# A change to a kernel

A Trainium2 kernel in raw Bass. Each change is traced through the code before it is run; then its result is given, and at the end why.

## The inputs

From the reference program:

~~~python
D_MODEL = 1024
BATCH = 1
SEQ = 1024
DEPTH = 2
H_DN = 4
DK_DN = 128
DV_DN = 128
DN_CONV = 4
DN_CHUNK = 64
H_FOX = 4
D_FOX = 128
D_DIFF = 64
H_DIFF = D_MODEL // (2 * D_DIFF)
ROPE_THETA = 10000.0
Q_BLOCK = 128
D_FF = 128 * ((8 * D_MODEL // 3 + 127) // 128)
FFN_CONV = 3
EPS = 1e-6
N_EVEN = (DEPTH + 1) // 2
N_ODD = DEPTH // 2
DN_QKV = H_DN * (2 * DK_DN + DV_DN)
EV_SIZES = (DN_QKV, H_DN * DV_DN, H_DN, H_DN, H_FOX * D_FOX, H_FOX * D_FOX, H_FOX * D_FOX, H_FOX)
EV_IN = DN_QKV + H_DN * DV_DN + 2 * H_DN + 3 * H_FOX * D_FOX + H_FOX
OD_IN = 3 * D_MODEL
kernel_name = 'hybrid_deltanet_fox_diffattn_convffn'
_drawn_inputs = setup_inputs
def setup_inputs(seed: int = 0) -> dict:
    key = jax.random.key(seed)
    ks = jax.random.split(key, 20)
    f32 = jnp.float32
    nrm = lambda kk, shape, scale: jax.random.normal(kk, shape, f32) * scale
    dt = jnp.exp(jax.random.uniform(ks[5], (N_EVEN, H_DN), f32, math.log(1e-3), math.log(1e-1)))
    return {
        'x': nrm(ks[0], (BATCH, SEQ, D_MODEL), 1.0),
        'ev_norm_w': 1.0 + nrm(ks[1], (N_EVEN, D_MODEL), 0.02),
        'ev_w_in': nrm(ks[2], (N_EVEN, D_MODEL, EV_IN), D_MODEL ** -0.5),
        'dn_conv_w': nrm(ks[3], (N_EVEN, DN_CONV, DN_QKV), DN_CONV ** -0.5),
        'dn_a_log': jnp.log(jax.random.uniform(ks[4], (N_EVEN, H_DN), f32, 1.0, 16.0)),
        'dn_dt_bias': dt + jnp.log(-jnp.expm1(-dt)),
        'dn_norm_w': 1.0 + nrm(ks[6], (N_EVEN, DV_DN), 0.02),
        'fox_f_bias': 2.0 + nrm(ks[7], (N_EVEN, H_FOX), 0.5),
        'ev_w_out': nrm(ks[8], (N_EVEN, D_MODEL, D_MODEL), D_MODEL ** -0.5),
        'od_norm_w': 1.0 + nrm(ks[9], (N_ODD, D_MODEL), 0.02),
        'od_w_in': nrm(ks[10], (N_ODD, D_MODEL, OD_IN), D_MODEL ** -0.5),
        'diff_lambda': nrm(ks[11], (N_ODD, 4, D_DIFF), 0.1),
        'diff_subln_w': 1.0 + nrm(ks[12], (N_ODD, 2 * D_DIFF), 0.02),
        'od_w_out': nrm(ks[13], (N_ODD, D_MODEL, D_MODEL), D_MODEL ** -0.5),
        'ffn_norm_w': 1.0 + nrm(ks[14], (DEPTH, D_MODEL), 0.02),
        'ffn_w_up': nrm(ks[15], (DEPTH, D_MODEL, 2 * D_FF), D_MODEL ** -0.5),
        'ffn_conv_w': nrm(ks[16], (DEPTH, FFN_CONV, D_FF), FFN_CONV ** -0.5),
        'ffn_conv_b': nrm(ks[17], (DEPTH, D_FF), 0.02),
        'ffn_w_down': nrm(ks[18], (DEPTH, D_FF, D_MODEL), D_FF ** -0.5),
        'final_norm_w': 1.0 + nrm(ks[19], (D_MODEL,), 0.02),
    }
def setup_inputs(seed=0):
    import zlib
    import numpy as np
    out = dict(_drawn_inputs(seed))
    spreads = {}
    factors = {'dn_norm_w': 5.028,
     'od_norm_w': 3.233,
     'diff_subln_w': 6.279,
     'ffn_norm_w': 2.696,
     'ffn_conv_b': 4.001,
     'final_norm_w': 2.837}
    for name, (base, spread) in spreads.items():
        noise = np.random.default_rng([zlib.crc32(name.encode()), seed]).standard_normal(out[name].shape)
        drawn = base * np.exp(spread * noise) if base else spread * noise
        out[name] = __import__('jax').numpy.asarray(drawn.astype(out[name].dtype))
    for name, factor in factors.items():
        out[name] = (out[name] * factor).astype(out[name].dtype)
    return out
~~~

## The kernel

This version passes the check below. Parts that the changes do not touch are left out, as marked.

~~~python
from contextlib import ExitStack
import numpy as np
import concourse.bass as bass
from concourse import mybir
F32, F32R, BF16 = mybir.dt.float32, mybir.dt.float32r, mybir.dt.bfloat16
ALU, ACT, AX = mybir.AluOpType, mybir.ActivationFunctionType, mybir.AxisListType
P = 128
D = 1024
S = 1024
KT = D // P
NT = S // P
HALF = 512
H_DN, H_FOX, H_DIFF = 4, 4, 8
DH = 64
# ... lines 15 to 18 left out
EPS = 1e-6
# ... lines 20 to 32 left out
assert N_BLOCKS % RING == 0
C_NORM = 0
C_DNCONV = C_NORM + 5 * KT
C_FFN = C_DNCONV + 12 * 4
C_DNW = C_FFN + 2 * FT * 4
C_SUBLN = C_DNW + 1
C_LAM = C_SUBLN + 1
C_ROW = C_LAM + 4 * DH
N_COLS = C_ROW + 3
R_BETA, R_G, R_F, R_TAIL = 0, 32, 64, 96
LEVELS = 6
SHARE = (25, 19, 16, 14, 13, 13, 13, 13, 18)
assert sum(SHARE) == 144
HALVES_DONE = [[j for j in range(6) if sum(SHARE[:n]) < 24 * (j + 1) <= sum(SHARE[:n + 1])] for n in range(9)]
assert all(len(x) < 2 for x in HALVES_DONE)
V_ROUNDS = (0, 2)
BESIDE = 3
PAUSES = dict(normed=26, turned=4, gated=4, paired=20, level_0=4,
              levels=((5, 7), (5, 7), (5, 7), (5, 7), (5, 5)), uw=4, state=((4, 6), (4, 10)))
assert (sum(n for n in PAUSES.values() if isinstance(n, int)) + sum(map(sum, PAUSES["levels"]))
        + sum(map(sum, PAUSES["state"]))) == 48 * BESIDE
KEPT = H_DN + 3 * H_FOX
assert (KEPT - 1) % BESIDE == 0
BUSY_TILES = (KEPT - 1) // BESIDE
rounds = lambda tile: 2 + tile + max(0, tile - 4) if tile else 1
class Chain:
    def __init__(self, engine, sem):
        self.engine, self.sem, self.start, self.n = engine, sem, 0, 0
    def __call__(self, instruction):
        instruction.then_inc(self.sem, 1)
        self.n += 1
        self.engine.wait_ge(self.sem, self.start + self.n)
    def enter(self, i, per, first=0):
        self.outer, self.per = self.start + self.n, per
        self.start, self.n = i * per + (self.outer - first * per), 0
    def leave(self, count):
        assert self.n == self.per, f"{self.engine}: {self.n} links in the body, not {self.per}"
        self.start, self.n = self.outer + count * self.per, 0
def build(nc, t, debug=None):
    with ExitStack() as ctx:
        sb = lambda name, shape, dt=F32: ctx.enter_context(nc.sbuf_tensor(name, shape, dt))
        X = sb("X", [P, KT, S])
        HNH = sb("HNH", [P, KT, S], F32R)
        HNL = sb("HNL", [P, KT, S], F32R)
        WRAW = sb("WRAW", [P, RING, D])
        WH = sb("WH", [P, RING, D], F32R)
        WL = sb("WL", [P, RING, D], F32R)
        ident = sb("ident", [P, P])
        ones = sb("ones", [P, P])
# ... lines 82 to 88 stand in the diff
            with ExitStack() as own:
                return {n: own.enter_context(nc.sbuf_tensor(n, s, d)) for n, (s, d) in shapes.items()}
        even = ExitStack()
        CHL = even.enter_context(nc.sbuf_tensor("CHL", [P, S], F32R))
        PJ = even.enter_context(nc.sbuf_tensor("PJ", [P, 2, HALF], F32))
        row = ([P, S], F32)
        row_r = ([P, S], F32R)
        dnp = stage(dn_conv=([P, 2, S], F32), dn_out=([P, 2, S], F32), lg=row, lg_a=row, lg_b=row, rst=row)
        four = ([P, 4, P], F32)
        dn = stage(
            SC=row, TE=([P, NT, P], F32), TKN=([P, NT, P], F32), GLB=([P, 4, 16], F32), SELG=([P, 4, P], F32),
            LM=([P, LEVELS, P], F32), MI=([P, P], F32), te=([P, P], F32), tkn=([P, P], F32), glt=([P, 4, 2], F32),
            qs=four, ks=four, vs=four, sq=four, kn=four, kb=four, qn=four, qg=four, kbg=four, kd=four, vb=four,
            knT=four, kbqT=([P, 4, 2, P], F32), qgT=four, dec=four, QKT=four, LT=four, u=four, wT=four, vn=four,
            St=four,
        )
        att = dict(
            rawq=row, rawk=row, rawv=row, QH=row_r, QL=row_r, KH=row_r, KL=row_r,
            VHL=([P, NT, 2, P], F32R), PTH=([P, NT, P], F32R), PTL=([P, NT, P], F32R),
            e0=([P, 2, S], F32), ot=([P, P], F32), sums=([P, 2, 2], F32), nmax=([P, 2], F32), rinv=([P, 4], F32),
        )
        fox = stage(**{f"f_{k}": v for k, v in att.items()}, SELC=([P, 4, P], F32), selc=([P, P], F32R))
        even.close()
        dif = stage(**{f"d_{k}": v for k, v in att.items()}, e1=row, xs=row, cosT=row, sinT=row,
                    dsc=([P, 8], F32))
        ost = stage(xt=([P, 2, S], F32))
        ffn = stage(
            HH=([P, 4, S], F32R), HL=([P, 4, S], F32R), cv=([P, 2, S], F32), hb=([P, S], F32), fp=([P, 2, 4], F32),
            sqb=([P, 2, S], F32), acc=row, rt=row,
        )
        sqb, acc, rt = ffn["sqb"], ffn["acc"], ffn["rt"]
        cv = ffn["cv"]
        ps = ctx.enter_context(nc.psum_tensor("ps", [P, 8, HALF], F32))
        bank = lambda b, n=1: ps[:, b:b + n, :].rearrange("p b c -> p (b c)")
        names = (
            "diagonal spread consts_in x_in rst_in spilled w_split w_split_hi blocks_freed first_half small_consts "
            "sq_done sq_added sum_ready root_ready hn_scaled hn_hi hn_ready out_scaled out_sent out_w "
            "kept_written z_in pe_chain pool_chain act_chain dve_chain stage_end "
            "conv_start conv_taps dn_silu rows_in rows_y rows_abs rows_l rows_scan rows_turned rows_kept "
            "rows_tail glb_ready te_ready chl_ready "
            "dn_loaded dn_staged dn_turn1 dn_square dn_ss dn_root dn_scale dn_turn2 dn_evac2 dn_pair dn_dec dn_exp dn_mask "
            "dn_x1t dn_x1 dn_lts dn_y dn_yc dn_p dn_xc dn_uw dn_uc dn_wc dn_ws dn_vn dn_o dn_s dn_sc dn_osq dn_oss "
            "dn_ort dn_on dn_ot dn_ow z_silu z_done "
            "o_hi o_split x_back xt_free out_added "
            "gate_mid gate_taps silu_done gated hid_hi hid_lo params_in down_ready down_added "
        ).split()
        sem = {n: ctx.enter_context(nc.semaphore(n)) for n in names}
        w_loaded = [ctx.enter_context(nc.semaphore(f"w_loaded{i}")) for i in range(RING)]
        kept_stored = [ctx.enter_context(nc.semaphore(f"kept_stored{i}")) for i in range(2)]
        x_part = [ctx.enter_context(nc.semaphore(f"x_part{i}")) for i in range(KT // 2)]
        dn_stored = [ctx.enter_context(nc.semaphore(f"dn_stored{i}")) for i in range(2)]
        for kind in "fd":
            for n in ("raw_written swapped_q swapped_k roped qk_hi qk_lo turned turn_hi turn_lo scored max_ready exped raw_in o_summed "
                      "combined pv_done squared ss_ready rootd o_scaled o_turned o_written sel_ready").split():
                sem[f"{kind}_{n}"] = ctx.enter_context(nc.semaphore(f"{kind}_{n}"))
# ... lines 144 to 200 left out
        def _(pool):
            def split(b, slot, turn):
                pool.wait_ge(w_loaded[slot], turn * 16 + 16)
                pool.tensor_tensor(WH[:, slot, :], WRAW[:, slot, :], ones[:, 0:1].to_broadcast([P, D]), ALU.mult).then_inc(
# ... lines 205 to 220 left out
            def rope(h, which):
# ... lines 222 to 225 left out
                pool.tensor_tensor(raw[:, :], raw[:, :], dif["xs"][:, :], ALU.add).then_inc(s["d_roped"], 1)
# ... lines 227 to 246 left out
        def stage_end(eng, n, wait=True):
# ... lines 248 to 251 left out
        def _(pe):
            def split_product(out, wh, wl, xh, xl, first, last):
                pe.matmul(out, wh, xh, start=first, stop=False)
                pe.matmul(out, wh, xl, start=False, stop=False)
                return pe.matmul(out, wl, xh, start=False, stop=last)
# ... lines 257 to 277 left out
            def norm(n):
                pe.wait_ge(s["sq_added"], 8 * n + 8)
                for tt in range(NT):
                    mm = pe.matmul(bank(6)[:, tt:tt + 1], acc[:, tt * P:tt * P + P], ones[:, 0:1], start=True, stop=True)
                mm.then_inc(s["sum_ready"], 1)
                pe.wait_ge(s["diagonal"], n + 1)
# ... lines 284 to 418 left out
            with pe.Fori(BUSY_TILES, NT) as i:
# ... lines 420 to 422 left out
            def attention(kind, buf, maps, heads, b0, halves_before):
# ... lines 424 to 496 left out
                def head(h, nxt):
                    m = 0
                    for tt in range(NT + 1):
                        n = SHARE[tt] if nxt is not None and kind == "d" else 0
                        if tt < NT:
# ... lines 502 to 506 left out
                        a, b = (n * 2 // 5, n * 4 // 5) if 0 < tt < NT else (n // 2, n)
# ... lines 508 to 510 left out
                        if tt == 0 and not (isinstance(h, int) and h == 0):
                            turn_o(h - 1, NT - 1)
# ... lines 513 to 529 left out
                turn_o(heads - 1, NT - 1)
# ... lines 531 to 546 left out
                    start = isinstance(n, int) and n == 0
                    if start:
                        project_arriving(norm_n, pos)
                    for j in range(1 if start else 0, 2):
                        tile = 2 * n + (2 * GROUPS * layer + j)
                        for part, read, bk in ((0, "gate_taps", 0), (1, "gated", 2)):
                            pe.wait_ge(s[read], tile)
                            for half in range(2):
                                project(pos + (2 * j + part), (b0 + off + 2 * j + part) % RING, half, bank(bk + half))
                def down(n, pos, off, par):
                    pe.wait_ge(s["w_split"], pos + 2)
                    pe.wait_ge(s["hid_lo"], 2 * n + (2 * GROUPS * layer + 2))
                    for m in range(KT):
                        g = 8 * n + (8 * GROUPS * layer + m)
                        pe.wait_ge(s["down_added"], g + 1)
                        for half in range(2):
                            for j in range(2):
                                slot = (b0 + off + j) % RING
                                cs, ts = slice(m * P, m * P + P), slice(half * HALF, half * HALF + HALF)
                                mm = split_product(bank(4 + 2 * (m % 2) + half), WH[:, slot, cs], WL[:, slot, cs],
                                                   ffn["HH"][:, 2 * par + j, ts], ffn["HL"][:, 2 * par + j, ts],
                                                   j == 0, j == 1)
                        if m < KT - 1:
                            mm.then_inc(s["down_ready"], 1)
                        else:
                            mm.then_inc(s["blocks_freed"], 2)
                up(0, b0, 0)
                with pe.Fori(0, (GROUPS - 1) // 2) as i:
                    for q in range(2):
                        up(2 * i + (1 + q), 12 * i + (b0 + 4 + 6 * q), 4 + 6 * q)
                        down(2 * i + q, 12 * i + (b0 + 8 + 6 * q), 8 + 6 * q, q)
                down(GROUPS - 1, b0 + 6 * GROUPS - 2, 6 * GROUPS - 2, (GROUPS - 1) % 2)
            attention("f", fox, 1, H_FOX, B_FOX, 0)
            stage_end(pe, 4)
            out_projection(B_EVOUT, 0)
            stage_end(pe, 5)
            norm(1)
            feed_forward(0, B_FFN0, 1)
            stage_end(pe, 6)
            norm(2)
            stage_end(pe, 7, wait=False)
            attention("d", dif, 2, H_DIFF, B_DIFF, 0)
            stage_end(pe, 8)
            out_projection(B_ODOUT, 8)
            stage_end(pe, 9)
            norm(3)
            feed_forward(1, B_FFN1, 3)
            stage_end(pe, 10)
            norm(4)
# ... lines 596 to 610 stand in the diff
                        act.activation(HNH[:, k, :], sqb[:, k % 2, :], ACT.Copy, scale=col(C_NORM + KT * n + k)).then_inc(
                            s["hn_hi"], 1)
                else:
                    for k in range(KT):
                        act.wait_ge(s["out_scaled"], k + 1)
                        act.activation(X[:, k, :], X[:, k, :], ACT.Copy, scale=col(C_NORM + KT * n + k)).then_inc(
                            s["out_w"], 1)
                        act.wait_ge(s["out_w"], k + 1)
                        act.dma_start(t["out"][k * P:(k + 1) * P, :], X[:, k, :]).then_inc(s["out_sent"], 16)
                    act.wait_ge(s["out_sent"], 16 * KT)
            act.dma_start(ident[:, :], t["ident"]).then_inc(s["x_in"], 16)
            act.dma_start(dn["SC"][:, 0:P], t["mask"]).then_inc(s["x_in"], 16)
            act.dma_start(cols[:, :], t["cols"]).then_inc(s["consts_in"], 16)
            for part in range(KT // 2):
                act.dma_start(X[:, 2 * part:2 * part + 2, :],
                              t["xT"][2 * part * P:(2 * part + 2) * P, :].rearrange("(k p) n -> p k n", p=P)).then_inc(
                    x_part[part], 16)
            act.dma_start(dnp["rst"][:, :], t["rst"]).then_inc(s["rst_in"], 16)
            for k in range(KT):
                if k % 2 == 0:
                    act.wait_ge(x_part[k // 2], 16)
                square(0, k)
# ... lines 633 to 638 stand in the diff
            for n in range(1, 13):
                act.wait_ge(s["blocks_freed"], n + 1)
                if n >= 3:
                    act.wait_ge(s["dn_silu"], n - 2)
                act.activation(dnp["dn_conv"][:, n % 2, :], bank(2 * (n % 2), 2), ACT.Copy,
                               scale=col(C_DNCONV + 4 * (n - 1) + 3)).then_inc(s["conv_start"], 1)
                act.wait_ge(s["conv_taps"], n + 1)
                if n >= 3:
                    act.wait_ge(dn_stored[n % 2], 16 * ((n - 1) // 2))
                act.activation(dnp["dn_out"][:, n % 2, :], dnp["dn_conv"][:, n % 2, :], ACT.Silu).then_inc(s["dn_silu"], 1)
                act.wait_ge(s["dn_silu"], n)
                act.dma_start(t["qkv"][n - 1, :, :], dnp["dn_out"][:, n % 2, :]).then_inc(dn_stored[n % 2], 16)
            def keep(e, half, bk):
                act.wait_ge(s["first_half"] if half == 0 else s["blocks_freed"], e + (B_Z + 1))
                if not (isinstance(e, int) and e == 0):
                    act.wait_ge(kept_stored[half], 16 * e)
                act.activation(PJ[:, half, :], bank(bk), ACT.Copy).then_inc(s["kept_written"], 1)
            act.wait_ge(s["rows_y"], 1)
            link(act.activation(dnp["lg_a"][:, :], dnp["lg"][:, :], ACT.Abs))
            link(act.activation(dnp["lg_a"][:, :], dnp["lg_a"][:, :], ACT.Exp, scale=-1.0))
            act.activation(dnp["lg_a"][:, :], dnp["lg_a"][:, :], ACT.Ln, bias=ones[:, 0:1]).then_inc(s["rows_l"], 1)
            act.activation(small[:, 0:1], col(C_ROW + 2), ACT.Exp).then_inc(s["rows_l"], 1)
            keep(0, 0, 2)
            keep(0, 1, 3)
            act.wait_ge(s["rows_scan"], 2)
            for q in range(2):
                act.wait_ge(dn_stored[q], 16 * 6)
            act.dma_start(dn["SELG"][:, :, :], t["selg"]).then_inc(s["rows_in"], 16)
            act.dma_start(dn["LM"][:, :, :], t["lm"]).then_inc(s["rows_in"], 16)
            act.dma_start(dn["MI"][:, :], t["mi"]).then_inc(s["rows_in"], 16)
            act.wait_ge(s["rows_in"], 48)
            for r in range(2):
                act.wait_ge(s["rows_turned"], r + 1)
                act.activation(dn["TKN"][:, 4 * r:4 * r + 4, :].rearrange("p t c -> p (t c)"), bank(4), ACT.Copy,
                               scale=-1.0).then_inc(s["rows_kept"], 1)
            act.wait_ge(s["rows_kept"], 2)
            act.activation(dn["TE"][:, :, :].rearrange("p t c -> p (t c)"),
                           dn["TKN"][:, :, :].rearrange("p t c -> p (t c)"), ACT.Exp, scale=-1.0).then_inc(s["te_ready"], 1)
            act.wait_ge(s["rows_turned"], 3)
            act.activation(dn["GLB"][:, :, :].rearrange("p h c -> p (h c)"), bank(5)[:, 0:64], ACT.Exp).then_inc(
                s["te_ready"], 1)
            stage_end(act, 1)
            d = dn
            flat = lambda a: a[:, :, :].rearrange("p h c -> p (h c)")
            def load_tile(i):
                qkv = t["qkv"].rearrange("(a h) p n -> a p h n", a=3)
                for a, n in enumerate(("qs", "ks", "vs")):
                    act.dma_start(d[n][:, :, :], qkv[a, :, :, bass.ts(i, P)]).then_inc(s["dn_loaded"], 16)
            def token_tile(i, busy, last=False):
                def beside(j):
                    if busy:
                        keep(BESIDE * i + (1 + j // 2), j % 2, j % 2)
                act.wait_ge(s["dn_turn1"], i + 1)
                act.activation(flat(d["u"]), bank(2), ACT.Square).then_inc(s["dn_square"], 1)
                act.activation(flat(d["wT"]), bank(3), ACT.Square).then_inc(s["dn_square"], 1)
                act.wait_ge(s["dn_ss"], i + 1)
                link(act.activation(small[:, 16:24], small[:, 8:16], ACT.Ln, bias=epsc[:, :]))
                act.activation(small[:, 16:24], small[:, 16:24], ACT.Exp, scale=-0.5).then_inc(s["dn_root"], 1)
                for n, (dst, bk) in enumerate(((d["knT"][:, :, :], 5), (d["kbqT"][:, :, 0, :], 6),
                                               (d["kbqT"][:, :, 1, :], 7), (d["qgT"][:, :, :], 2))):
                    act.wait_ge(s["dn_turn2"], 4 * i + n + 1)
                    act.activation(dst, bank(bk).rearrange("p (h c) -> p h c", h=4), ACT.Copy).then_inc(s["dn_evac2"], 1)
                beside(0)
                act.wait_ge(s["dn_dec"], i + 1)
                act.activation(flat(d["dec"]), flat(d["dec"]), ACT.Exp).then_inc(s["dn_exp"], 1)
                beside(1)
                for lv in range(1, LEVELS):
                    act.wait_ge(s["dn_y"], (LEVELS - 1) * i + lv)
                    act.activation(flat(d["sq"]), bank(7), ACT.Copy).then_inc(s["dn_yc"], 1)
                    if lv in (2, 4):
                        beside(1 + lv // 2)
                act.wait_ge(s["dn_uw"], 2 * i + 2)
                act.activation(flat(d["wT"]), bank(4), ACT.Copy).then_inc(s["dn_wc"], 1)
                if not last:
                    load_tile(i + 1)
                beside(4)
                act.wait_ge(s["dn_o"], 2 * i + 2)
                act.activation(flat(d["sq"]), bank(7), ACT.Square).then_inc(s["dn_osq"], 1)
                act.wait_ge(s["dn_oss"], i + 1)
# ... lines 718 to 723 stand in the diff
            load_tile(0)
            act.preload_act_table_set(exp_ln)
            with act.Fori(0, BUSY_TILES) as i:
                link.enter(i, 2)
                token_tile(i, True)
            link.leave(BUSY_TILES)
            with act.Fori(BUSY_TILES, NT - 1) as i:
                link.enter(i, 2, BUSY_TILES)
                token_tile(i, False)
            link.leave(NT - 1 - BUSY_TILES)
            token_tile(NT - 1, False, last=True)
            stage_end(act, 2)
# ... lines 736 to 741 stand in the diff
                g = lambda n: buf[f"{kind}_{n}"]
                scale = DH ** -0.5 if kind == "d" else P ** -0.5
                def evacuate(hp, j):
                    if j % 2 == 0:
                        act.wait_ge(s["first_half"], 3 * hp + (half0 + j // 2 + 1))
                    else:
                        act.wait_ge(s["blocks_freed"], 3 * hp + (b0 + j // 2 + 1))
                    dst = g(("rawq", "rawk", "rawv")[j // 2])[:, (j % 2) * HALF:(j % 2 + 1) * HALF]
                    b = j if isinstance(hp, int) and hp == 0 and j < 4 else j % 2
                    act.activation(dst, bank(b), ACT.Copy, scale=scale if j < 2 else 1.0).then_inc(
                        z("raw_written"), 1)
                def qk_high(h, which):
                    name, raw = ("QH", "rawq") if which == 0 else ("KH", "rawk")
                    if which == 0 and kind == "d":
                        act.wait_ge(z("roped"), 2 * h + 2)
                    elif which == 0:
                        act.wait_ge(z("raw_in"), 48 * h + 48)
                    act.activation(g(name)[:, :], g(raw)[:, :], ACT.Copy,
                                   scale=scale if kind == "f" and which == 0 else 1.0).then_inc(z("qk_hi"), 1)
                def o_root(h, tt):
                    if kind == "d":
                        act.wait_ge(z("o_summed"), 8 * h + tt + 1)
                        act.activation(bank(7)[:, 3 * P:4 * P], g("ot")[:, :], ACT.Square,
                                       accum_out=buf["dsc"][:, 0:1]).then_inc(z("squared"), 1)
                        act.wait_ge(z("squared"), 8 * h + tt + 1)
                        link(act.activation(buf["dsc"][:, 2:3], buf["dsc"][:, 0:1], ACT.Ln, scale=1.0 / P,
                                            bias=epsc[:, :]))
                        act.activation(buf["dsc"][:, 2:3], buf["dsc"][:, 2:3], ACT.Exp, scale=-0.5).then_inc(
                            z("rootd"), 1)
                def o_write(h, tt):
                    act.wait_ge(z("o_turned"), 8 * h + tt + 1)
                    act.activation(X[:, o_tile + h, tt * P:(tt + 1) * P], bank(7)[:, 2 * P:3 * P], ACT.Copy,
                                   scale=small[:, 40:41] if kind == "d" else 1.0).then_inc(z("o_written"), 1)
                def turned_high(h, tt, r):
                    act.wait_ge(z("turned"), 14 * h + (rounds(tt) + r + 1))
                    if r == 0 and tt:
                        act.wait_ge(z("pv_done"), 8 * h + tt)
                    c = min(4, tt + 1 - 4 * r)
                    act.activation(g("PTH")[:, 4 * r:4 * r + c, :],
                                   bank(6)[:, 0:c * P].rearrange("p (j c) -> p j c", j=c), ACT.Copy).then_inc(
                        z("turn_hi"), 1)
                def exponent(h, tt, m):
                    n = P * (tt + 1)
                    if m == 0 and tt >= 2:
                        act.wait_ge(z("turned"), 14 * h + rounds(tt - 1))
                    act.wait_ge(z("max_ready"), (8 * h + tt) * maps + m + 1)
                    act.activation(g("e0")[:, tt % 2, 0:n] if m == 0 else buf["e1"][:, 0:n], bank(2 + 2 * m, 2)[:, 0:n],
                                   ACT.Exp, bias=g("nmax")[:, m:m + 1],
                                   accum_out=g("sums")[:, tt % 2, m:m + 1]).then_inc(z("exped"), 1)
# ... lines 791 to 794 left out
                def head(h, nxt):
                    for tt in range(NT + 1):
                        if tt >= 2:
                            o_root(h, tt - 2)
                        elif tt == 0 and not (isinstance(h, int) and h == 0):
                            o_root(h - 1, NT - 1)
# ... lines 801 to 806 left out
                        elif tt == 0 and not (isinstance(h, int) and h == 0):
                            o_write(h - 1, NT - 1)
                        if tt < NT:
                            exponent(h, tt, 0)
                        if tt > 4:
                            turned_high(h, tt - 1, 1)
                        if tt < NT and maps == 2:
                            exponent(h, tt, 1)
                        if tt == 1:
                            v_high(h, 1)
                        if nxt is not None:
                            if tt == 0 and kind == "d":
                                act.wait_ge(z("qk_lo"), 2 * h + 2)
                            for j in HALVES_DONE[tt] if kind == "d" else ():
                                evacuate(nxt, j)
                            if tt == NT - 1:
                                qk_high(nxt, 0)
                                qk_high(nxt, 1)
                for j in range(6) if kind == "d" else ():
                    evacuate(0, j)
                act.preload_act_table_set(exp_ln)
                qk_high(0, 0)
                qk_high(0, 1)
                head(0, 1)
                with act.Fori(1, heads - 1) as h:
                    link.enter(h, links, 1)
                    head(h, h + 1)
                link.leave(heads - 2)
                head(heads - 1, None)
                o_root(heads - 1, NT - 1)
                o_write(heads - 1, NT - 1)
            def out_projection(x_src, first, norm_n):
                for k in range(KT):
                    act.activation(HNH[:, k, :], X[:, k, :], ACT.Copy).then_inc(s["o_hi"], 1)
                for m in range(KT):
                    if m >= 2:
                        act.wait_ge(s["out_added"], first + m - 1)
                    act.dma_start(ost["xt"][:, m % 2, :], x_src[m * P:(m + 1) * P, :]).then_inc(s["x_back"], 16)
                    act.wait_ge(s["x_back"], 16 * (first + m + 1))
                    if m >= 2:
                        square(norm_n, m - 2)
                for k in range(KT - 2, KT):
                    act.wait_ge(s["out_added"], first + k + 1)
                    square(norm_n, k)
            def feed_forward(layer, b0):
                def tile(n, j, pos, par):
                    g = 2 * n + (2 * GROUPS * layer + j)
                    act.wait_ge(s["blocks_freed"], pos + (2 * j + 1))
                    act.wait_ge(s["params_in"], n + (GROUPS * layer + 1))
                    if not (isinstance(n, int) and n == 0 and j == 0 and layer == 0):
                        act.wait_ge(s["gated"], g)
                    act.activation(cv[:, j, :], bank(0, 2), ACT.Identity, scale=ffn["fp"][:, j, 2:3],
                                   bias=ffn["fp"][:, j, 3:4]).then_inc(s["gate_mid"], 1)
                    act.wait_ge(s["gate_taps"], g + 1)
# ... lines 861 to 866 stand in the diff
                    for q in range(2):
                        for j in range(2):
                            tile(2 * i + (1 + q), j, 12 * i + (b0 + 4 + 6 * q), (1 + q) % 2)
                for k in range(KT):
                    act.wait_ge(s["down_added"], 8 * GROUPS * layer + 8 * (GROUPS - 1) + k + 3)
                    square(2 * layer + 2, k)
            act.dma_start(fox["SELC"][:, :, :], t["selc"]).then_inc(s["rows_in"], 16)
            attention("f", fox, 1, H_FOX, B_FOX, B_FOX, 4, 0)
            stage_end(act, 4)
            out_projection(t["xT"], 0, 1)
            stage_end(act, 5)
            norm(1)
            feed_forward(0, B_FFN0)
            stage_end(act, 6)
            act.dma_start(t["spill"].rearrange("(k p) n -> p k n", p=P), X[:, :, :]).then_inc(s["spilled"], 16)
            norm(2)
            act.wait_ge(s["spilled"], 16)
            stage_end(act, 7)
            act.dma_start(dif["cosT"][:, :], t["cosT"]).then_inc(s["spilled"], 16)
            act.dma_start(dif["sinT"][:, :], t["sinT"]).then_inc(s["spilled"], 16)
            act.wait_ge(s["spilled"], 48)
            act.wait_ge(s["rows_scan"], 4)
            act.activation(small[:, 44:46], small[:, 42:44], ACT.Exp).then_inc(s["rows_l"], 1)
            attention("d", dif, 2, H_DIFF, B_DIFF, B_DIFF - FT, 0, NT)
            stage_end(act, 8)
            out_projection(t["spill"], 8, 3)
            stage_end(act, 9)
            norm(3)
            feed_forward(1, B_FFN1)
            stage_end(act, 10)
            norm(4)
        @block.vector
        def _(dve):
            link = Chain(dve, s["dve_chain"])
            def add_square(n, k):
                dve.wait_ge(s["sq_done"], 8 * n + k + 1)
                if k == 0:
                    op = dve.tensor_copy(acc[:, :], sqb[:, 0, :])
                else:
                    dve.wait_ge(s["sq_added"], 8 * n + k)
# ... lines 907 to 916 stand in the diff
                        if k >= 2:
                            dve.wait_ge(s["hn_ready"], 8 * n + k - 1)
                        dve.tensor_tensor(sqb[:, k % 2, :], X[:, k, :], bank(6, 2), ALU.mult).then_inc(s["hn_scaled"], 1)
                    scaled(0)
                    for k in range(KT):
                        if k + 1 < KT:
                            scaled(k + 1)
                        dve.wait_ge(s["hn_hi"], 8 * n + k + 1)
                        dve.scalar_tensor_tensor(out=HNL[:, k, :], in0=sqb[:, k % 2, :], scalar=col(C_NORM + KT * n + k),
                                                 in1=HNH[:, k, :], op0=ALU.mult, op1=ALU.subtract).then_inc(
                            s["hn_ready"], 1)
                else:
                    for k in range(KT):
                        dve.tensor_tensor(X[:, k, :], X[:, k, :], bank(6, 2), ALU.mult).then_inc(s["out_scaled"], 1)
            link(dve.memset(ones[:, :], 1.0))
            link(dve.memset(epsc[:, :], EPS))
            link(dve.memset(small[:, :], 0.0))
            dve.memset(small[:, 1:2], 0.0).then_inc(s["down_added"], 2)
            dve.wait_ge(s["consts_in"], 16)
            dve.wait_ge(s["x_in"], 32)
            link(dve.tensor_copy(identb[:, :], ident[:, :]))
            dve.tensor_copy(maskb[:, :], dn["SC"][:, 0:P]).then_inc(s["small_consts"], 1)
            for k in range(KT):
                add_square(0, k)
            dve.wait_ge(s["rst_in"], 16)
            norm(0)
            for n in range(1, 13):
                dve.wait_ge(s["conv_start"], n)
                buf, src = dnp["dn_conv"][:, n % 2, :], bank(2 * (n % 2), 2)
                for back in range(1, 4):
                    op = dve.scalar_tensor_tensor(out=buf[:, back:S], in0=src[:, 0:S - back],
                                                  scalar=col(C_DNCONV + 4 * (n - 1) + 3 - back), in1=buf[:, back:S],
                                                  op0=ALU.mult, op1=ALU.add)
                    if back < 3:
                        link(op)
                    else:
                        op.then_inc(s["conv_taps"], 1)
            dve.wait_ge(s["conv_taps"], 13)
            lg, la, lb = dnp["lg"], dnp["lg_a"], dnp["lg_b"]
            dve.tensor_scalar(lg[:, :], lg[:, :], col(C_ROW + 1), col(C_ROW), ALU.add, ALU.mult).then_inc(s["rows_y"], 1)
            dve.wait_ge(s["rows_l"], 2)
            link(dve.scalar_tensor_tensor(out=lb[:, :], in0=lg[:, :], scalar=0.0, in1=la[:, :], op0=ALU.max, op1=ALU.add))
            link(dve.tensor_scalar(lb[:, :], lb[:, :], small[:, 0:1], -1.0, ALU.mult, ALU.mult))
            SC = dn["SC"]
            dve.tensor_tensor_scan(lg[:, :], dnp["rst"][:, :], lb[:, :], 0.0, ALU.mult, ALU.add).then_inc(s["rows_scan"], 1)
            dve.wait_ge(s["rows_scan"], 1)
            link(dve.tensor_copy(la[:, :], lg[:, :]))
            g_rows = la[R_G:R_G + 32, :].rearrange("p (n c) -> p n c", c=CHUNK)
            link(dve.tensor_tensor(
                la[R_TAIL:R_TAIL + 32, :].rearrange("p (n c) -> p n c", c=CHUNK),
                g_rows[:, :, CHUNK - 1:CHUNK].to_broadcast([32, S // CHUNK, CHUNK]), g_rows, ALU.subtract))
# ... lines 968 to 980 left out
            wide = lambda c: c.unsqueeze(2).to_broadcast([P, 4, P])
            with dve.Fori(0, NT) as i:
# ... lines 983 to 988 left out
                link(dve.tensor_reduce(small[:, 8:12], d["u"][:, :, :], AX.X, ALU.add))
                dve.tensor_reduce(small[:, 12:16], d["wT"][:, :, :], AX.X, ALU.add).then_inc(s["dn_ss"], 1)
                dve.wait_ge(s["dn_root"], i + 1)
                def newton(y, x, tmp, add, mul):
                    link(dve.tensor_scalar(tmp, x, mul, add, ALU.mult, ALU.add))
                    link(dve.tensor_tensor(tmp, tmp, y, ALU.mult))
                    link(dve.tensor_tensor(tmp, tmp, y, ALU.mult))
                    link(dve.tensor_scalar(tmp, tmp, -0.5, 1.5, ALU.mult, ALU.add))
                    link(dve.tensor_tensor(y, y, tmp, ALU.mult))
                newton(small[:, 16:24], small[:, 8:16], small[:, 32:40], EPS, 1.0)
# ... lines 999 to 1009 left out
                link(dve.tensor_tensor(d["dec"][:, :, :], b4(5), wide(d["tkn"][:, R_G:R_G + 4]), ALU.add))
                dve.tensor_scalar(d["dec"][:, :, :], d["dec"][:, :, :], 0.0, None, ALU.min).then_inc(s["dn_dec"], 1)
                dve.wait_ge(s["dn_exp"], i + 1)
                link(dve.tensor_tensor(d["dec"][:, :, :], d["dec"][:, :, :],
                                       d["MI"][:, :].unsqueeze(1).to_broadcast([P, 4, P]), ALU.mult))
# ... lines 1015 to 1018 left out
                def level(lv):
                    dst = d["kn"] if lv == 0 else d[["kn", "kb"][lv % 2]]
                    return dve.tensor_tensor(dst[:, :, :], d["LT"][:, :, :],
                                             d["LM"][:, lv, :].unsqueeze(1).to_broadcast([P, 4, P]), ALU.mult)
                id4 = ident[:, :].unsqueeze(1).to_broadcast([P, 4, P])
# ... lines 1024 to 1026 left out
                dve.tensor_tensor(d["vs"][:, :, :], d["kn"][:, :, :], id4, ALU.add).then_inc(s["dn_xc"], 1)
                dve.wait_ge(s["dn_x1t"], i + 1)
                dve.tensor_tensor(d["qs"][:, :, :], b4(6), id4, ALU.add).then_inc(s["dn_xc"], 1)
                for lv in range(1, LEVELS):
# ... lines 1031 to 1034 left out
                    dve.tensor_tensor(d["vs"][:, :, :], d["vs"][:, :, :], b4(2), ALU.add).then_inc(s["dn_xc"], 1)
                    if lv < LEVELS - 1:
                        dve.tensor_tensor(d["qs"][:, :, :], d["qs"][:, :, :], b4(5), ALU.add).then_inc(s["dn_xc"], 1)
                dve.wait_ge(s["dn_uw"], 2 * i + 1)
                link(dve.tensor_copy(d["u"][:, :, :], b4(3)))
                for c in range(2):
# ... lines 1041 to 1045 left out
                    for h in range(4):
                        dve.scalar_tensor_tensor(out=d["St"][:, h, :], in0=d["St"][:, h, :], scalar=d["glt"][:, h, c:c + 1],
                                                 in1=b4(2)[:, h, :], op0=ALU.mult, op1=ALU.add).then_inc(s["dn_sc"], 1)
                    dve.wait_ge(s["dn_sc"], 8 * i + 8 + 4 * c)
                dve.wait_ge(s["dn_osq"], i + 1)
                dve.tensor_reduce(small[:, 24:28], d["sq"][:, :, :], AX.X, ALU.add).then_inc(s["dn_oss"], 1)
                dve.wait_ge(s["dn_ort"], i + 1)
                newton(small[:, 28:32], small[:, 24:28], small[:, 32:36], EPS, 1.0 / P)
                dve.tensor_tensor(d["dec"][:, :, :], b4(7), wide(small[:, 28:32]), ALU.mult).then_inc(s["dn_on"], 1)
            link.leave(NT)
# ... lines 1056 to 1060 left out
            def attention(kind, buf, maps, heads, links):
# ... lines 1062 to 1072 left out
                def o_scale(h, tt):
# ... lines 1074 to 1078 left out
                    dve.scalar_tensor_tensor(out=g("ot")[:, :], in0=bank(7)[:, P:2 * P], scalar=ri, in1=g("ot")[:, :],
                                             op0=ALU.mult, op1=ALU.add).then_inc(
                        z("o_summed" if kind == "d" else "o_scaled"), 1)
                    if kind == "d":
                        dve.wait_ge(z("squared"), 8 * h + tt + 1)
                        dve.tensor_scalar(buf["dsc"][:, 1:2], buf["dsc"][:, 0:1], 1.0 / P, EPS, ALU.mult, ALU.add).then_inc(
# ... lines 1085 to 1089 left out
                        link(dve.tensor_scalar(w, w, -0.5, 1.5, ALU.mult, ALU.add))
# ... lines 1091 to 1106 left out
                def combine(h, tt):
# ... lines 1108 to 1110 left out
                    link(dve.reciprocal(g("rinv")[:, tt % 4:tt % 4 + 1], su(0)))
                    if kind == "d":
                        w = buf["dsc"][:, 4:5]
                        dve.wait_ge(z("exped"), (8 * h + tt + 1) * maps)
                        link(dve.reciprocal(w, su(1)))
                        link(dve.tensor_scalar(w, w, su(0), small[:, 41:42], ALU.mult, ALU.mult))
                        dve.scalar_tensor_tensor(out=g("e0")[:, tt % 2, 0:n], in0=buf["e1"][:, 0:n], scalar=w,
                                                 in1=g("e0")[:, tt % 2, 0:n], op0=ALU.mult, op1=ALU.add).then_inc(
                            z("combined"), 1)
                def head(h, nxt):
                    if kind == "f":
                        dve.tensor_copy(buf["selc"][:, :], buf["SELC"][:, h, :]).then_inc(z("sel_ready"), 1)
                    for tt in range(NT + 1):
                        if tt >= 2:
                            o_scale(h, tt - 2)
                        elif tt == 0 and not (isinstance(h, int) and h == 0):
                            o_scale(h - 1, NT - 1)
                        if tt == 0:
                            v_low(h, 0)
                        if tt < NT:
# ... lines 1131 to 1133 left out
                        if tt < NT and maps == 2:
# ... lines 1135 to 1139 left out
                        if tt < NT:
                            combine(h, tt)
                        if kind == "f" and nxt is not None and tt == NT - 1:
# ... lines 1143 to 1153 left out
                o_scale(heads - 1, NT - 1)
            def out_projection(b0, first, norm_n):
# ... lines 1156 to 1159 left out
                for m in range(KT):
                    dve.wait_ge(s["blocks_freed"], b0 + m + 1)
                    dve.wait_ge(s["x_back"], 16 * (first + m + 1))
                    dve.tensor_tensor(X[:, m, :], bank(2 * (m % 2), 2), ost["xt"][:, m % 2, :], ALU.add).then_inc(
# ... lines 1164 to 1167 left out
            def feed_forward(layer, b0, links):
# ... lines 1169 to 1175 left out
                def tile(n, j, pos, par):
# ... lines 1177 to 1179 left out
                    for back in (1, 2):
                        op = dve.scalar_tensor_tensor(out=c[:, back:S], in0=ga[:, 0:S - back],
                                                      scalar=ffn["fp"][:, j, 2 - back:3 - back], in1=c[:, back:S],
                                                      op0=ALU.mult, op1=ALU.add)
# ... lines 1184 to 1193 left out
                def add_down(n, pos, last=False):
                    for m in range(KT):
# ... lines 1196 to 1200 left out
                        dve.tensor_tensor(X[:, m, :], X[:, m, :], bank(4 + 2 * (m % 2), 2), ALU.add).then_inc(
                            s["down_added"], 1)
                        if last and m:
                            add_square(2 * layer + 2, m - 1)
                    if last:
# ... lines 1206 to 1217 left out
                add_down(GROUPS - 1, b0 + 6 * GROUPS - 2, last=True)
            dve.wait_ge(s["rows_in"], 64)
            attention("f", fox, 1, H_FOX, 2 * NT)
# ... lines 1221 to 1233 left out
            dve.tensor_reduce(small[:, 42:44], e[:, 0:2 * DH].rearrange("p (a b) -> p a b", a=2), AX.X, ALU.add).then_inc(
# ... lines 1235 to 1238 left out
            link(dve.tensor_scalar(small[:, 41:42], small[:, 41:42], -LAMBDA_INIT, None, ALU.add))
            attention("d", dif, 2, H_DIFF, 6 * NT)
# ... lines 1241 to 1270 left out
def _column_blocks(w):
    n = w.shape[1] // P
    return w.reshape(KT, P, n, P).transpose(2, 1, 0, 3).reshape(n, P, D)
def _layout(a):
# ... lines 1275 to 1277 left out
    logits = np.zeros((D, P), np.float32)
    for r, n in ((R_BETA, 2), (R_G, 3), (R_F, 7)):
        logits[:, r:r + 4] = part(n)
    per_head = lambda q, k, v: np.stack([q, k, v], axis=1).reshape(-1, P, D)
    blocks = [_column_blocks(logits), _column_blocks(part(0)), _column_blocks(part(1)),
              per_head(*(_column_blocks(part(n)) for n in (4, 5, 6))), _column_blocks(a["ev_w_out"][0])]
    def feed_forward(layer):
        gate, val = np.split(_column_blocks(a["ffn_w_up"][layer]), 2)
        down = a["ffn_w_down"][layer].reshape(FT, P, D)
# ... lines 1287 to 1310 left out
    for r, sign, bias, alog in ((R_BETA, -1.0, None, None), (R_G, 1.0, a["dn_dt_bias"][0], a["dn_a_log"][0]),
                                (R_F, -1.0, a["fox_f_bias"][0], None)):
        cols[r:r + 4, C_ROW] = sign
        if bias is not None:
            cols[r:r + 4, C_ROW + 1] = bias
# ... lines 1316 to 1318 left out
def kernel(**inputs):
# ... lines 1320 to 1325 left out
    t["out"] = nc.dram_tensor("out_T", [D, S], F32, kind="ExternalOutput").ap()
    t["qkv"] = nc.dram_tensor("qkv_scratch", [12, P, S], F32, kind="Internal").ap()
    t["kept"] = nc.dram_tensor("projections_scratch", [KEPT, P, S], F32, kind="Internal").ap()
    t["spill"] = nc.dram_tensor("x_scratch", [D, S], F32, kind="Internal").ap()
# ... lines 1330 to 1332 left out
~~~

## The check

Each version is built for the chip and then run in the instruction-level simulator with its race detector on. The run must end, and the outputs must be finite and agree with the reference within bounds. A version can fail by a data race, a semaphore race, a deadlock, NaN or inf, wrong values, a read of memory that it has not written, or a refusal by the build. The simulator fills memory that was never written with NaN and refuses most reads of bytes that still belong to an earlier tile.

## Change 1, to the kernel above

~~~diff
--- before.py
+++ after.py
@@ -82,7 +82,7 @@
         cols = sb("cols", [P, N_COLS])
         epsc = sb("epsc", [P, 1])
         small = sb("small", [P, 64])
-        tok = sb("tok", [P, NT])
+        tok = sb("tok", [P, 3 * NT])
         identb = sb("identb", [P, P], BF16)
         maskb = sb("maskb", [P, P], BF16)
         def stage(**shapes):
@@ -596,15 +596,17 @@
         @block.scalar
         def _(act):
             link = Chain(act, s["act_chain"])
+            silu = "silu_and_others"
             exp_ln = "natural_log_exp_and_others"
             def square(n, k):
                 if k >= 2:
                     act.wait_ge(s["sq_added"], 8 * n + k - 1)
                 act.activation(sqb[:, k % 2, :], X[:, k, :], ACT.Square).then_inc(s["sq_done"], 1)
             def norm(n):
+                act.preload_act_table_set(exp_ln)
                 act.wait_ge(s["sum_ready"], n + 1)
-                act.activation(tok[:, :], bank(6)[:, 0:NT], ACT.Sqrt, bias=epsc[:, :], scale=1.0 / D).then_inc(
-                    s["root_ready"], 1)
+                link(act.activation(tok[:, 0:NT], bank(6)[:, 0:NT], ACT.Ln, bias=epsc[:, :], scale=1.0 / D))
+                act.activation(tok[:, 0:NT], tok[:, 0:NT], ACT.Exp, scale=-0.5).then_inc(s["root_ready"], 1)
                 if n < 4:
                     for k in range(KT):
                         act.wait_ge(s["hn_scaled"], 8 * n + k + 1)
@@ -633,6 +635,7 @@
             act.wait_ge(s["consts_in"], 16)
             act.wait_ge(s["small_consts"], 1)
             norm(0)
+            act.preload_act_table_set(silu)
             act.wait_ge(s["blocks_freed"], 1)
             act.wait_ge(s["hn_ready"], 8)
             act.activation(dnp["lg"][:, :], bank(0, 2), ACT.Copy).then_inc(s["conv_taps"], 1)
@@ -718,6 +721,8 @@
                 link(act.activation(small[:, 28:32], small[:, 24:28], ACT.Ln, bias=epsc[:, :], scale=1.0 / P))
                 act.activation(small[:, 28:32], small[:, 28:32], ACT.Exp, scale=-0.5).then_inc(s["dn_ort"], 1)
                 beside(5)
+                if last:
+                    act.preload_act_table_set(silu)
                 act.wait_ge(s["dn_ot"], i + 1)
                 act.activation(X[:, 0:4, bass.ts(i, P)], bank(5).rearrange("p (h c) -> p h c", h=4), ACT.Copy,
                                scale=col(C_DNW)).then_inc(s["dn_ow"], 1)
@@ -736,6 +741,7 @@
             act.wait_ge(s["z_in"], 16)
             for n in range(H_DN):
                 act.activation(X[:, H_DN + n, :], X[:, H_DN + n, :], ACT.Silu).then_inc(s["z_silu"], 1)
+            act.preload_act_table_set(exp_ln)
             stage_end(act, 3)
             def attention(kind, buf, maps, heads, b0, half0, o_tile, links):
                 z = lambda n: s[f"{kind}_{n}"]
@@ -861,6 +867,7 @@
                     act.activation(cv[:, j, :], cv[:, j, :], ACT.Silu).then_inc(s["silu_done"], 1)
                     act.wait_ge(s["gated"], g + 1)
                     act.activation(ffn["HH"][:, 2 * par + j, :], ffn["hb"][:, :], ACT.Copy).then_inc(s["hid_hi"], 1)
+                act.preload_act_table_set(silu)
                 for j in range(2):
                     tile(0, j, b0, 0)
                 with act.Fori(0, (GROUPS - 1) // 2) as i:
@@ -907,10 +914,16 @@
                     op = dve.tensor_tensor(acc[:, :], acc[:, :], sqb[:, k % 2, :], ALU.add)
                 op.then_inc(s["sq_added"], 1)
             def norm(n):
+                y, x, step = (tok[:, a * NT:a * NT + NT] for a in range(3))
+                dve.wait_ge(s["sum_ready"], n + 1)
+                link(dve.tensor_scalar(x, bank(6)[:, 0:NT], 1.0 / D, EPS, ALU.mult, ALU.add))
                 dve.wait_ge(s["root_ready"], n + 1)
-                link(dve.reciprocal(tok[:, :], tok[:, :]))
+                link(dve.tensor_tensor(step, y, y, ALU.mult))
+                link(dve.tensor_tensor(step, step, x, ALU.mult))
+                link(dve.tensor_scalar(step, step, -0.5, 1.5, ALU.mult, ALU.add))
+                link(dve.tensor_tensor(y, y, step, ALU.mult))
                 dve.tensor_tensor(rt[:, :].rearrange("p (t c) -> p t c", t=NT), ident[:, :].unsqueeze(1).to_broadcast([P, NT, P]),
-                                  tok[:, :].unsqueeze(2).to_broadcast([P, NT, P]), ALU.mult).then_inc(s["diagonal"], 1)
+                                  y.unsqueeze(2).to_broadcast([P, NT, P]), ALU.mult).then_inc(s["diagonal"], 1)
                 dve.wait_ge(s["spread"], n + 1)
                 if n < 4:
                     def scaled(k):
~~~

### Trace

1. The diff in order.
 - `tok` grows from `[P, NT]` to `[P, 3 * NT]`, that is from 32 to 96 bytes per partition.
 - ACT gains the name `silu = "silu_and_others"`.
 - ACT `norm` preloads `exp_ln`. It replaces one Sqrt of `bank(6)[:, 0:NT]` by a linked Ln into `tok[:, 0:NT]` and an Exp in place, which increments `root_ready`.
 - A silu preload follows `norm(0)`.
 - A silu preload stands in `token_tile` under `if last`.
 - An `exp_ln` preload follows the `z_silu` loop.
 - A silu preload opens `feed_forward`.
 - DVE `norm` waits on `sum_ready`, computes `x` from bank 6, waits on `root_ready`, runs four linked Newton instructions and builds the diagonal from `y`.

2. Does every reader and writer of `tok` name the right columns? With NT = 8, the slices are y = 0:8, x = 8:16 and step = 16:24, and the tile has 24 columns. ACT writes 0:8, which is `y`. DVE writes `x` before use, and `step` is written by `y*y` before it is read. The generator is unpacked into exactly three names. `y.unsqueeze(2).to_broadcast([P, NT, P])` starts from `[P, 8]`, as the old `tok[:, :]` did. No column is read unwritten. The growth is 64 bytes per partition, and the full sum cannot be formed because `RING` is left out.

3. Is the formula right? PE leaves the sum of squares for token tile tt in column tt of bank 6. ACT computes Ln(sum/D + EPS), then Exp(-0.5 times that), which is 1/sqrt(x). DVE computes x = sum * (1/D) + EPS. The four instructions give step = y², then y²x, then 1.5 - 0.5y²x, then y times that. This is one Newton step for the inverse square root. The old path took Sqrt and then `reciprocal`, so the removed reciprocal has its counterpart. The Skill page "ScalarE: Activation LUTs" warns that Exp carries an error of up to some hundred ULP; a relative error of about 1e-5 is squared by the Newton step. Squares plus a positive EPS keep the Ln argument positive.

4. Is each same-engine dependence waited for? On ACT, `link(... ACT.Ln ...)` increments `act_chain` and waits before Exp reads `tok[:, 0:NT]`. On DVE, x is linked before it is used; each of step, step, step and y is linked before the next instruction. The diagonal instruction reads the new `y` after its link. DVE reads ACT's `y` only after `root_ready >= n + 1`, which Exp increments once per call: for n = 0, 2 and 4 the wait values are 1, 3 and 5.

5. Do the added links break a counted loop? ACT gains one link per norm, and DVE goes from one link to five. All calls of `norm` stand outside `Fori`. `enter` records `outer = start + n`, then `leave` restores it plus `count * per`. For ACT, `norm(0)` makes n = 1, and later links from the rows stage raise it further; `link.enter(i, 2)` starts from that total. A busy token tile has the `dn_ss` link and the `dn_ort` link, which are two, as asserted. For the second loop, `first = BUSY_TILES` cancels the skipped iterations. The d and f attention loops take their `links` argument per head, and norm adds nothing inside. Waits stay exact and no `assert self.n == self.per` changes.

6. Can a later norm overwrite `tok` too early? DVE reads `y` for norm n in the diagonal instruction, which increments `diagonal`. PE waits `diagonal >= n + 1`, and its spread result releases DVE's `scaled`, which increments `hn_scaled`. ACT waits `hn_scaled >= 8n + 1` before its normalised copies. ACT's next Ln comes after these, so the old read is finished. DVE's own x and step reuse lies behind its links and the same `spread` wait. For n = 3 to 4 the chain is the same.

7. Can PE overwrite bank 6 while x is being formed? PE writes columns 0 to 7 and increments `sum_ready` on the last matmul. The spread goes into bank 6 only after `diagonal`. That increment stands after DVE's linked read of bank 6 and after `root_ready`, which follows ACT's linked Ln. Neither read meets a later write.

8. Are the two new readers of bank 6 ordered against each other? ACT waits `sum_ready >= n + 1` and runs `act.activation(tok[:, 0:NT], bank(6)[:, 0:NT], ACT.Ln, ...)`. DVE waits for the same value and runs `dve.tensor_scalar(x, bank(6)[:, 0:NT], ...)`. Nothing orders them; the old DVE code touched no PSUM before `root_ready`. Both only read, so the bytes cannot differ by order. The Trainium skill's PSUM page, however, says that a ScalarE read together with a VectorE read of one bank and quadrant raises `PSUM_COLLISION` on the chip and can return wrong data. This is a real hazard for silicon. Whether the simulator's race detector reports a pair of reads is not shown by the printed lines. As a memory dependence there is no write in the pair. The point stays open as the one risk.

9. Do the PSUM operands meet the operand rules? DVE takes one fp32 PSUM tensor input and writes SBUF; ACT likewise. Bank 6 columns 0:8 are 4-byte aligned. EPS and 1/D are immediates.

10. Do the preloads change results? The passing code preloads `exp_ln` and still runs Silu later with no printed silu preload, and Sqrt in the old `norm(1)` after it. So a function outside the preloaded set receives its own load; the activation page says a back-end pass inserts one before each activation that needs it. After `norm(0)`, `lg` copies, dn_conv and Silu follow. In the last token tile the remaining printed instruction is a Copy, then z's Silu. After z come Copy, Exp, Square and Ln, and in `feed_forward` Identity, Silu, Copy and Square. The preload carries no semaphore and touches no tensor. `last` defaults to False inside the loops and is True only outside them. The skill does not list `silu_and_others` by name; the form matches the other set names, so a refusal is only a small risk.

11. Can the new wait on `sum_ready` hang? DVE's norm(n) comes after its eight `add_square` calls for n, which give `sq_added` 8n + 8; PE waits for exactly that and then increments `sum_ready`. PE needs nothing later from DVE before this. For n = 0 that is 8 additions and `sum_ready` = 1; for n = 4 it is 40 and 5. No cycle appears.

12. Weighing: formula, links, reuse of `tok` and waits close. The riskiest new access is DVE's read of bank 6 beside ACT's read. Its writers are closed off by `sum_ready` before and `diagonal` after, so only a detector that counts two reads as a bank conflict would stop it. The next risk is the set name. The forecast is a pass with a substantial share for the bank conflict.

Verdict before the run: it passes the check (chance of passing: 62 in 100).

### Result

The version failed with a data race.

~~~text
PsumBankConflict: PSUM bank conflict (core 0): Activation READ(ps) and the earlier DVE READ(ps) both use PSUM bank 6, partitions 0-31, and nothing orders them: the earlier instruction is DVE instruction #15 and engine Activation is only synchronized with DVE instructions through #14.
Prior Instruction I-9087 : DVE TensorScalarPtr wait:S[sum_ready]>=1 out=[dt.float32@tok_set+8:[[24, 128], [1, 8]]] in=[dt.float32@ps_set+3072:[[4096, 128], [1, 8]], 0.0009765625, 0.000001] op0=AluOpType.mult reverse0=False op1=AluOpType.add reverse1=False apply_transpose=False is_tensor_scalar_addr=False is_scalar_tensor_tensor=False is_tensor_tensor_scan=False negate_second_output=False  update:S[dve_chain]++1
Current Instruction I-7179 : ACT Activation wait:S[sum_ready]>=1 out=[dt.float32@tok_set:[[24, 128], [1, 8]]] in=[dt.float32@ps_set+3072:[[4096, 128], [1, 8]], dt.float32@epsc_set:[[1, 128], [1, 1]], 0.0009765625, 0] func=ActivationFunctionType.Ln  update:S[act_chain]++1
~~~

## Trying a fix

Step 8 found this fault. Both waits, `sum_ready` >= 1, are those of `norm(0)`: I-7179 is ACT's Ln, I-9087 is DVE's `x`, instruction #15. ACT is synchronized only through #14. DVE must read bank 6 after `root_ready`, which follows the linked Ln.

~~~diff
--- before.py
+++ after.py
@@ -917,6 +917,6 @@
                 y, x, step = (tok[:, a * NT:a * NT + NT] for a in range(3))
                 dve.wait_ge(s["sum_ready"], n + 1)
+                dve.wait_ge(s["root_ready"], n + 1)
                 link(dve.tensor_scalar(x, bank(6)[:, 0:NT], 1.0 / D, EPS, ALU.mult, ALU.add))
-                dve.wait_ge(s["root_ready"], n + 1)
                 link(dve.tensor_tensor(step, y, y, ALU.mult))
                 link(dve.tensor_tensor(step, step, x, ALU.mult))
~~~

Exp increments `root_ready` only after the link has waited for Ln, so DVE's read of bank 6 now follows ACT's. PE's spread still waits for `diagonal`, behind the linked read. The five DVE links and every wait value stay the same, and ACT needs nothing from DVE between Ln and Exp, so no cycle appears. The same order holds in all five norms. What remains is a later fault that this stop hid, such as wrong values. Chance of passing: 90 in 100.

The patched version passed the check.

The run confirms the order: both reads of bank 6 still happen, DVE's after ACT's, so the patch cures the fault; the patched version was not run on a chip. `x` can no longer be formed beside ACT's Ln and Exp, an overlap the change allowed. The remaining `sum_ready` wait in DVE's `norm` is implied by `root_ready`. The shared `norm` covers all five calls, so no other printed place needs mending.

## Why change 1 failed

The rule that decides the case is that no two of TensorE, ScalarE and VectorE may access one PSUM bank and quadrant at once, reads against reads included. The Trainium skill's page on PSUM gives it for the chip, where colliding readers mostly get wrong data, and the check enforces it. Before the change, DVE's `norm` touched no PSUM ahead of `root_ready`. Nothing keeps these 8-column reads from overlapping on a chip; whether they do was not run.

The trace in hindsight. Step 8 found the exact pair and cited the PSUM page, then left it open with "Whether the simulator's race detector reports a pair of reads is not shown", and step 12 forecast a pass. It assumed that a detector might follow only dependences with a write. The check's text names a data race and not bank conflicts, but the page counts reads against reads as a collision. Together with the two equal `sum_ready` waits, that made a failure the better forecast.

Step 7's "Neither read meets a later write" is sound but answers only the question about writes. Step 9's "EPS and 1/D are immediates" holds for DVE; ACT takes EPS from the tile `epsc`, as `bias=epsc[:, :]` shows, which had no part in the failure. Step 5's count of links, from one to five on DVE, agrees with the printed lines.

The small risk in step 10 did not come true: the failing version was already built and running when it stopped, so the set name was accepted. The pass of the patched version also bears out the formula of step 3 and the waits of steps 4 and 11 within the check's bounds.

To carry over. When a change adds an access to PSUM by TensorE, ScalarE or VectorE, find what orders it against every access by the other two to that bank and quadrant, reads included. Two waits on the same producer's semaphore order neither reader against the other.
